# A change to a kernel

A Trainium2 kernel in raw Bass. Each change is traced through the code before it is run; then its result is given, and at the end why.

## The inputs

From the reference program:

~~~python
D_MODEL = 1024
BATCH = 1
SEQ = 256
DEPTH = 1
HG_HEADS = 4
HG_KDIM = 128
HG_VDIM = 128
HG_WIDTH = HG_HEADS * HG_KDIM
CHUNK = 32
LRU_WIDTH = 512
LRU_BLOCKS = 8
LRU_BLOCK_DIM = LRU_WIDTH // LRU_BLOCKS
CONV_WIDTH = 4
LRU_C = 8.0
D_MIX = HG_WIDTH + LRU_WIDTH
D_IN = 4 * HG_WIDTH + 2 * LRU_WIDTH
D_FF = -(-8 * D_MODEL // (3 * 256)) * 256
EPS = 1e-6
D_MIX_2 = D_MODEL
HEAD_DIM = 64
RET_WIDTH = D_MIX_2 // 2
SB_WIDTH = D_MIX_2 - RET_WIDTH
N_RET_HEADS = RET_WIDTH // HEAD_DIM
N_SB_HEADS = SB_WIDTH // HEAD_DIM
RET_CHUNK = 128
SB_BLOCK = 128
ROPE_BASE = 10000.0
IN_COLS = 4 * RET_WIDTH + 3 * SB_WIDTH
N_KEYS = 128
N_EXPERTS = N_KEYS * N_KEYS
PEER_HEADS = 8
PEER_TOPK = 16
PEER_QDIM = 256
PEER_HALF = PEER_QDIM // 2
PEER_BLOCK = 128
_drawn_inputs = setup_inputs
def setup_inputs(seed=0):
    out = dict(first_inputs(seed))
    for name, value in second_inputs(seed + 1).items():
        if name != "x":
            out[name + "_2"] = value
    return out
def setup_inputs(seed=0):
    import zlib
    import numpy as np
    out = dict(_drawn_inputs(seed))
    spreads = {}
    factors = {'hg_norm_w': 3.828,
     'lru_ba': 38.463,
     'lru_bx': 24.39,
     'sb_q_gain_2': 2.954,
     'sb_k_gain_2': 2.955,
     'ffn_norm_w': 3.146}
    for name, (base, spread) in spreads.items():
        noise = np.random.default_rng([zlib.crc32(name.encode()), seed]).standard_normal(out[name].shape)
        drawn = base * np.exp(spread * noise) if base else spread * noise
        out[name] = __import__('jax').numpy.asarray(drawn.astype(out[name].dtype))
    for name, factor in factors.items():
        out[name] = (out[name] * factor).astype(out[name].dtype)
    return out
~~~

## The kernel

This version passes the check below. Parts that the changes do not touch are left out, as marked.

~~~python
import math
from contextlib import ExitStack
import numpy as np
import concourse.bass as bass
from concourse import mybir
ALU = mybir.AluOpType
ACT = mybir.ActivationFunctionType
F32 = mybir.dt.float32
F32R = mybir.dt.float32r
U32 = mybir.dt.uint32
I32 = mybir.dt.int32
AX_X = mybir.AxisListType.X
T = 256
D = 1024
KD = D // 128
FF = 2816
NF = FF // 128
CH = 32
NCH = T // CH
LRU_C = 8.0
EPS = 1e-6
SLOTS = 16
WS = 6
NEXP = 16384
NEG = -3.0e38
VEC = {}
_at = 0
for _name, _n in (("mix", 8), ("ffn", 8), ("fin", 8), ("n1", 8), ("n2", 8), ("conv", 16), ("convb", 4), ("ba", 4),
                  ("bx", 4), ("la", 4), ("lb0", 4), ("lb1", 4), ("hgn", 1), ("retg", 4), ("sbq", 1), ("sbk", 1),
                  ("sbo", 1), ("adab", 48), ("c", 8)):
    VEC[_name] = (_at, _n)
    _at += _n
NVEC = _at
CST = {}
_at = 0
for _name, _n in (("ones", 128), ("invf", 1), ("eps", 1), ("eps2", 1), ("one", 1), ("zero", 1), ("iota", 16), ("ident", 128),
                  ("rot", 128), ("bd64", 128), ("tri", 128), ("sbm", 128), ("hgm", 128), ("fold", 32)):
    CST[_name] = (_at, _n)
    _at += _n
NCST = _at
NFIRST = CST["ident"][0]
def shape_constants():
    c = np.zeros((128, NCST), np.float32)
    def put(name, a):
        s, n = CST[name]
        c[:, s:s + n] = np.asarray(a, np.float32).reshape(128, n)
    p = np.arange(128)
    put("ident", np.eye(128))
    rot = np.zeros((128, 128))
    for m in range(128):
        if m % 64 < 32:
            rot[m + 32, m] = -1.0
        else:
            rot[m - 32, m] = 1.0
    put("rot", rot)
    put("ones", np.ones((128, 128)))
    put("bd64", (p[:, None] // 64 == p[None, :] // 64) / 64.0)
    put("tri", p[:, None] > p[None, :])
    put("sbm", p[:, None] < p[None, :])
    put("hgm", (p[:, None] // CH == p[None, :] // CH) & (p[:, None] <= p[None, :]))
    put("fold", p[:, None] % 32 == np.arange(32)[None, :])
    put("iota", np.tile(np.arange(16), (128, 1)))
    put("invf", np.float32(10000.0) ** (-(p % 32).astype(np.float32) / np.float32(32)))
    put("eps", np.full(128, EPS))
    put("eps2", np.full(128, EPS * EPS))
    put("one", np.ones(128))
    dec = np.zeros((128, 8, T), np.float32)
    rel = np.arange(T)[None, :] - p[:, None]
    for h in range(8):
        lg = np.float32(np.log1p(-(2.0 ** (-5.0 - h))))
        dec[:, h] = np.where(rel >= 0, np.exp(np.float64(lg) * np.maximum(rel, 0)) * 0.125, 0.0)
    return c, dec.reshape(128, 8 * T)
class Steps:
    def __init__(self, sem):
        self.sem, self.n, self.value = sem, 0, {}
    def up(self, name):
        self.n += 1
        assert self.value.setdefault(name, self.n) == self.n, name
        return self.sem, 1
    def at(self, name):
        return self.sem, self.value.get(name, 1)
class Blank:
    def __getattr__(self, name):
        return lambda *a, **k: self
class Lookahead:
    def __init__(self, groups):
        self.groups, self.now, self.next, self.held = groups, 0, 0, 0
# ... lines 88 to 100 left out
def build(nc, xT, vecs, cst, decay, pos, w_in, w_out, w_gu, w_down, ada, w_in2, w_out2, w_q, w_iv, w_sv, w_rv, subk, lru_w,
          peer, out):
    ctx = ExitStack()
    with ctx:
        def sb(name, n, dt=F32):
            return ctx.enter_context(nc.sbuf_tensor(name, [128, n], dt))
        def sem(name):
            return ctx.enter_context(nc.semaphore(name))
        with nc.sbuf_tensor("ring_lo", [128, SLOTS * 1024], F32R) as ring_lo, \
                nc.sbuf_tensor("skip0", [128, 2 * 1024], F32), \
                nc.sbuf_tensor("skip1", [128, 12 * 1024], F32), \
                nc.sbuf_tensor("ahi", [128, 4 * T], F32R) as ahi, nc.sbuf_tensor("alo", [128, 4 * T], F32R) as alo:
            pass
        ring_sb = sb("ring_sb", SLOTS * 1024)
        arena = sb("arena", 14 * 1024)
        subk_sb = sb("subk_sb", 2048)
        with nc.sbuf_tensor("whi_rows", [128, WS * 1024], F32) as whi_rows, nc.sbuf_tensor("x_rows", [128, 4096], F32) as x_rows:
            pass
        whi = sb("whi", WS * 1024, F32R)
        xhi = sb("xhi", 2048, F32R)
        xlo = sb("xlo", 2048, F32R)
        red = sb("red", 192)
        hT = sb("hT", 2048)
        xn = sb("xn", 2048)
        sq = sb("sq", 2048)
        cs = sb("cs", NCST)
        vv = sb("vv", NVEC)
        cosT = sb("cosT", T)
        sinT = sb("sinT", T)
        rstd = sb("rstd", 512)
        stdt = sb("stdt", 512)
        small = sb("small", 256)
        idsb = sb("idsb", 256, U32)
        halves = sb("halves", 4, U32)
        tiu = sb("tiu", 32, U32)
        bcu = sb("bcu", 16, U32)
        abu = sb("abu", 32, U32)
        pb = [ctx.enter_context(nc.psum_tensor(f"pb{i}", [128, 512], F32)) for i in range(8)]
        def blk(i, n=1024):
            return arena[:, i * 1024:i * 1024 + n]
        def v3(ap, m):
            return ap.rearrange("p (n m) -> p n m", m=m)
        def half(ap, i):
            return ap[:, i * 512:(i + 1) * 512]
        def one_(ap, h):
            return ap[:, h * T:(h + 1) * T]
        def c_(name):
            s, n = CST[name]
            return cs[:, s:s + n]
        def vc(name, j=0, n=1):
            s = VEC[name][0] + j
            return vv[:, s:s + n]
        hk = lambda k: one_(hT, k)
        xk = lambda k: one_(xn, k)
        hi_of = lambda k: one_(xhi, k)
        lo_of = lambda k: one_(xlo, k)
        ah_of = lambda j: one_(ahi, j % 4)
        al_of = lambda j: one_(alo, j % 4)
        kc = lambda k: slice(k * 128, (k + 1) * 128)
        MUL, ADD, SUB, MAX, MIN = ALU.mult, ALU.add, ALU.subtract, ALU.max, ALU.min
        LNEXP, SIGM, GELU = "natural_log_exp_and_others", "sigmoid_and_others", "gelu_and_others"
        s_x = [sem(f"s_x{i}") for i in range(4)]
        s_cst, s_cst2, s_vec, s_pos, s_sub, s_out = (sem(n) for n in ("s_cst", "s_cst2", "s_vec", "s_pos", "s_sub", "s_out"))
        s_slot = [sem(f"s_slot{i}") for i in range(SLOTS + 8)]
        s_row = [sem(f"s_row{i}") for i in range(16)]
        s_up = [sem(f"s_up{i}") for i in range(2)]
        HI, LOV, USED = (Steps(sem(n)) for n in ("s_hi_split", "s_rest_split", "s_unit_used"))
        XHI, XLO, GHI, GLO = (Steps(sem(n)) for n in ("s_x_hi", "s_x_rest", "s_glu_hi", "s_glu_rest"))
        PN, AN, VN = (Steps(sem(n)) for n in ("s_pe_norm", "s_act_norm", "s_dve_norm"))
        PH, AH, VH = (Steps(sem(n)) for n in ("s_pe_hgrn", "s_act_hgrn", "s_dve_hgrn"))
        PL, AL, VL = (Steps(sem(n)) for n in ("s_pe_lru", "s_act_lru", "s_dve_lru"))
        PG, AG, VG = (Steps(sem(n)) for n in ("s_pe_ffn", "s_act_ffn", "s_dve_ffn"))
        PM, AM, VM = (Steps(sem(n)) for n in ("s_pe_mod", "s_act_mod", "s_dve_mod"))
        PS, AS, VS = (Steps(sem(n)) for n in ("s_pe_sb", "s_act_sb", "s_dve_sb"))
        PR, AR, VR = (Steps(sem(n)) for n in ("s_pe_ret", "s_act_ret", "s_dve_ret"))
        PQ, AQ, VQ = (Steps(sem(n)) for n in ("s_pe_query", "s_act_query", "s_dve_query"))
        VT, VTI = Steps(sem("s_dve_topk")), Steps(sem("s_dve_ids"))
        AE = Steps(sem("s_act_gate"))
        VD, AD, PU = (Steps(sem(n)) for n in ("s_dve_dots", "s_act_weights", "s_pe_rows"))
        VO = Steps(sem("s_dve_out"))
        ALL = [HI, LOV, USED, XHI, XLO, GHI, GLO, PN, AN, VN, PH, AH, VH, PL, AL, VL, PG, AG, VG, PM, AM, VM, PS, AS, VS,
               PR, AR, VR, PQ, AQ, VQ, VT, VTI, AE, VD, AD, PU, VO]
        units, place, nth, before, last, groups = [], [], [], [], {}, []
        def unit(src, where=None):
            w = len([p for p in place if p >= 0]) % SLOTS if where is None else where
            u = len(units)
            units.append(src)
            place.append(w)
            before.append(last.get(w))
            nth.append(1 if before[u] is None else nth[before[u]] + 1)
            last[w] = u
            return u
        def pairs(us):
            for i in range(0, len(us), 2):
                groups.append(us[i:i + 2])
# ... lines 196 to 207 left out
        for j in range(NF + 2):
            if j < NF:
                U_gate.append(unit(w_gu[j]))
                U_up.append(unit(w_gu[NF + j]))
                groups.append([U_gate[j], U_up[j]])
            n = len(U_ada)
            for _ in range(min(48 - n, 2 + (j < 5))):
                k, c = ada_kc(len(U_ada))
                U_ada.append(unit(ada[k * 128:(k + 1) * 128, c * 1024:(c + 1) * 1024]))
            ada_at.append(range(n, len(U_ada)))
            if j >= 2:
                U_dn.append(unit(w_down[j - 2]))
                if j < NF:
                    groups.append([U_dn[j - 2]])
        groups.append(U_dn[NF - 2:])
# ... lines 223 to 230 left out
        at = len(units) + len(units) % 2
# ... lines 232 to 234 left out
        half_at = {u: i % WS for i, u in enumerate(SPLIT)}
        nsplit = {u: i for i, u in enumerate(SPLIT)}
        ada_of = {u: n for n, u in enumerate(U_ada)}
# ... lines 238 to 288 left out
        peer_halves = peer.rearrange("e (h d) -> (e h) d", h=2)
# ... lines 290 to 300 left out
        rows_at = [ring_sb[:, p * 2048:(p + 1) * 2048] for p in range(SLOTS // 2)] + [blk(6, 2048), xn[:, :]]
        rows_at += [whi_rows[:, i * 1024:(i + 2) * 1024] for i in range(0, WS, 2)] + [x_rows[:, i * 2048:(i + 1) * 2048] for i in range(2)]
        rows_at += [blk(12, 2048)]
# ... lines 304 to 311 left out
        ADDED = {"n0": 6, "n1": 6, "n2": 4}
        def Sof(c):
            return Sst[:, (c % NS) * 512:(c % NS + 1) * 512]
        def sq_slot(k):
            return 0 if k == 0 else 2 + (k - 1) % 6
        def diag(ap):
            return bass.AP(ap.tensor, ap.offset, [ap.ap[0], [256, 2], [1, 128]])
        where = {}
        row_of = {}
        def sync(e):
            for i in range(4):
                e.dma_start(half(hT, i), half(xT, i)).then_inc(s_x[i], 16)
            e.dma_start(cs[:, 0:NFIRST], cst[:, 0:NFIRST]).then_inc(s_cst, 16)
            e.dma_start(vv[:, :], vecs).then_inc(s_vec, 16)
            for u, src in enumerate(units):
                if u == 2:
                    e.dma_start(cs[:, NFIRST:], cst[:, NFIRST:]).then_inc(s_cst2, 16)
                    e.dma_start(posi, pos.to_broadcast([128, T])).then_inc(s_pos, 16)
                if u in U_f[0:2]:
                    continue
                if before[u] is not None:
                    e.wait_ge(*freed(before[u]))
                if place[u] >= SLOTS:
                    e.wait_ge(*USED.at(U_rg[3]))
                e.dma_start(slot(u), src).then_inc(s_slot[place[u]], 16)
            e.wait_ge(s_out, 64)
        def pe(e):
            freed_at = {}
            turn, ring = [0], [[0, 1, 2, 3]]
            def bank(until, i=None):
                if i is None:
                    i = ring[0][turn[0] % len(ring[0])]
                    turn[0] += 1
                if freed_at.get(i) is not None:
                    st_, name = freed_at[i]
                    e.wait_ge(*st_.at(name))
                freed_at[i] = until
                return i
            def keep_clock(n, of=None):
                b = bank(None)
                of = c_("ones") if of is None else of
                for _ in range(n):
                    e.matmul(pb[b][:, 0:128], of, of, start=True, stop=True, skip_group_check=True)
            def product(o, u, c, k, xh, xl, start, skip, fresh=False):
                if fresh:
                    e.wait_ge(*XHI.at(fresh))
                e.matmul(o, hi_w(u)[:, c], xh(k), start=start, stop=False, skip_group_check=skip)
                if fresh:
                    e.wait_ge(*XLO.at(fresh))
                e.matmul(o, hi_w(u)[:, c], xl(k), start=False, stop=False, skip_group_check=skip)
            def gemm(us, name, until, mid=None, fresh=None):
                b = bank(until)
                where[name] = b
                if fresh is not None:
                    for u in us:
                        e.wait_ge(*HI.at(u))
                    for k in range(KD):
                        for i, u in enumerate(us):
# ... lines 370 to 377 left out
                for i, u in enumerate(us):
# ... lines 379 to 388 left out
            def gemm_tok(us4, name, until, mid=None):
                bs = [bank((until[0], (until[1], tile))) for tile in range(2)]
                where[name] = bs
                for i, u in enumerate(us4):
# ... lines 393 to 404 left out
            def sums(name, keep, until):
# ... lines 406 to 409 left out
                e.matmul(pb[b][:, 0:T], c_("ones"), sq[:, 0:T], start=True, stop=False)
                for k in range(ADDED[name], KD):
                    e.wait_ge(*AN.at((name, "sq", k)))
                    mm = e.matmul(pb[b][:, 0:T], c_("ones"), one_(sq, sq_slot(k)), start=False, stop=k == KD - 1)
                mm.then_inc(*PN.up(name))
                keep_clock(keep[1]) if keep[1] else None
            def plain_sums():
                b = where["x1"] = bank((AN, "x1ln"))
                e.wait_ge(*VN.at(("x1", "part", 2)))
                e.matmul(pb[b][:, 0:T], c_("ones"), x1s[:, 0:T], start=True, stop=True).then_inc(*PN.up("x1"))
            def residual(us8, name, steps_, between):
                bs = []
                def first(i):
                    bs.append(bank((steps_, (name, 2 * i + 1))))
                    where[name, i] = bs[i]
                    for j, u in enumerate(us8[2 * i:2 * i + 2]):
# ... lines 426 to 437 left out
                for i in range(4):
                    if i == 3:
                        first(3)
                    for j, u in enumerate(us8[2 * i:2 * i + 2]):
# ... lines 442 to 459 left out
            for tile in range(2):
                b = bank((AH, ("kT", tile)), 4 + tile)
                for h in range(4):
                    tr = e.transpose(pb[b][:, h * 128:(h + 1) * 128], sf[:, h * T + tile * 128:h * T + tile * 128 + 128], c_("ident"))
# ... lines 464 to 525 left out
            def hg_norm():
                for hp in range(2):
                    b = bank((AH, ("hln", hp)), 4 + hp)
                    e.wait_ge(*AH.at(("hsq", hp)))
                    e.matmul(pb[b][:, :], c_("ones"), half(sq, hp), start=True, stop=True).then_inc(*PH.up(("hn", hp)))
            residual(U_wo, "wo", VN, hg_norm)
            sums("n1", (4, 10), (AN, ("n1", "ln")))
            def fold_sums(half_):
# ... lines 534 to 536 left out
                for q in range(4):
                    mm = e.matmul(pb[b][32 * q:32 * q + 32, 0:24], c_("fold"), red[:, 96 * half_ + q:96 * half_ + 96:4], start=True, stop=True)
# ... lines 539 to 542 left out
            for j in range(NF):
                gemm([U_gate[j], U_up[j]], ("gu", j), (VG, ("glu", j)), fresh="n1" if j == 0 else None)
                if j < 2:
                    continue
# ... lines 547 to 585 left out
            def pair_out(ws, v, h, b):
                o = (h // 2 % 2) * T
                for i, w in enumerate(ws):
                    e.matmul(pb[b][64 * i:64 * i + 64, o:o + T], v[:, (h + i) * 64:(h + i + 1) * 64], w[:, 0:T], start=True, stop=False,
                             skip_group_check=True)
                return [e.matmul(pb[b][64 * i:64 * i + 64, o + 128:o + T], v[:, 512 + (h + i) * 64:512 + (h + i + 1) * 64], w[:, T:T + 128],
                                 start=False, stop=True, skip_group_check=True) for i, w in enumerate(ws)]
            def group_sum(st_, name, src_steps, src):
# ... lines 594 to 596 left out
                e.matmul(pb[b][:, :], c_("bd64"), src, start=True, stop=True).then_inc(*PS.up(name))
# ... lines 598 to 605 left out
            def sb_weights(h):
# ... lines 607 to 610 left out
                e.matmul(pb[b][:, 0:384], c_("tri"), st[n], start=True, stop=False, skip_group_check=True)
                e.matmul(pb[b][:, 128:256], c_("ones"), st[n][:, 256:384], start=False, stop=True,
# ... lines 613 to 631 left out
            def rope_turn(name, i):
# ... lines 633 to 635 left out
                e.matmul(pb[b2][:, :], c_("rot"), half(raw, i), start=True, stop=True).then_inc(*PR.up((name, "rot", i)))
# ... lines 637 to 672 left out
            def ret_mean(i):
# ... lines 674 to 676 left out
                e.matmul(pb[b][:, :], c_("bd64"), half(yr, i), start=True, stop=True).then_inc(*PR.up(("ym", i)))
            def ret_norm(i):
# ... lines 679 to 681 left out
                e.matmul(pb[b][:, :], c_("bd64"), half(tmp, i), start=True, stop=True).then_inc(*PR.up(("yn", i)))
# ... lines 683 to 691 left out
            def first_out(i, ks, o):
                for j, u in enumerate(U_wo2[2 * i:2 * i + 2]):
# ... lines 694 to 702 left out
            def second_out(i):
                for j, u in enumerate(U_wo2[2 * i:2 * i + 2]):
                    o = pb[6 + i // 2][:, (i % 2) * 256 + j * 128:(i % 2) * 256 + j * 128 + 128]
                    for n, k in enumerate((4, 5, 6, 7, 0, 1, 2, 3)):
                        mm = e.matmul(o, slot(u)[:, kc(k)], xk(k)[:, 128:256], start=n == 0, stop=n == KD - 1)
                    mm.then_inc(*USED.up(u))
# ... lines 709 to 736 left out
            e.matmul(pb[b][:, 0:128], c_("ones"), sq[:, 0:128], start=True, stop=False)
            e.wait_ge(*AN.at(("n3", "sq", 7)))
            e.matmul(pb[b][:, 0:128], c_("ones"), one_(sq, sq_slot(7))[:, 0:128], start=False, stop=True).then_inc(*PN.up(("n3", 0)))
# ... lines 740 to 742 left out
            e.matmul(pb[b][:, 0:1], rstd[:, 0:128], c_("ident")[:, 0:1], start=True, stop=True).then_inc(*PN.up("rtok"))
            def query_tile(h, tile):
                b = where["qry", h, tile] = bank((AQ, ("qry", h, tile)))
                for k in range(KD):
                    e.wait_ge(*AN.at(("n3", "full", k, tile)))
                    for j in range(2):
                        u = U_wq[2 * h + j]
                        if k == 0 and tile == 0:
                            e.wait_ge(*landed(u))
                        mm = e.matmul(pb[b][:, j * 128:(j + 1) * 128], slot(u)[:, kc(k)], xk(k)[:, tile * 128:(tile + 1) * 128],
                                      start=k == 0 and j == 0, stop=k == KD - 1, skip_group_check=True)
                        if k == KD - 1 and tile == 1:
                            mm.then_inc(*USED.up(u))
                        elif k == KD - 1 and j == 1:
                            mm.then_inc(*PQ.up(("qry", h)))
# ... lines 758 to 765 left out
            def scores(h, tiles):
                name = (h,) if len(tiles) == 2 else (h, tiles[0])
                b = where[("SC",) + name] = bank((AQ, ("SC",) + name))
                e.wait_ge(*AQ.at(("qry",) + name))
                for i, tile in enumerate(tiles):
                    for p in range(2):
                        c = (2 * h + p) % 8
                        mm = e.matmul(pb[b][:, (2 * i + p) * 128:(2 * i + p + 1) * 128],
                                      qry[h % 2][:, p * T + tile * 128:p * T + tile * 128 + 128],
                                      sub[h // 4][:, c * 128:(c + 1) * 128], start=True, stop=True)
                mm.then_inc(*PQ.up(("SC",) + name))
            def turned(src, tile, name):
                for g in range(2):
                    b = bank((AQ, (name, g)))
                    where[name, g] = b
                    for n in range(4):
                        mm = e.transpose(pb[b][:, n * 128:(n + 1) * 128], src(4 * g + n)[:, tile * 128:(tile + 1) * 128], c_("ident"))
                    mm.then_inc(*PQ.up((name, g)))
            def gate_rows():
                for g in range(2):
                    b = bank((AQ, ("g2b", g)))
                    where["g2b", g] = b
                    for n in range(4):
                        k = 4 * g + n
                        e.wait_ge(*VQ.at(("dg", k)))
                        mm = e.matmul(pb[b][:, n * 128:(n + 1) * 128], c_("ones"), dg[:, k * 128:(k + 1) * 128], start=True, stop=True)
                    mm.then_inc(*PQ.up(("g2b", g)))
            def add_rows(i):
                for col in GR[i]:
                    tile = col // 128
                    o = rows_at[row_of[col][0]]
                    begin, end = col % 128 == 0, col % 128 == 127
                    if begin:
                        bank((VO, (tile, 0)), 4 + 2 * tile)
                        bank((VO, (tile, 1)), 5 + 2 * tile)
                    if col >= 254:
                        e.wait_ge(s_up[col - 254], 16)
                    else:
                        e.wait_ge(s_row[row_of[col][0]], row_of[col][1])
                    e.wait_ge(*AD.at(("dg", col)))
                    mm = e.matmul(pb[4 + 2 * tile][:, :], dgr[col % 8], o[:, 1024:1536], start=begin, stop=end)
                    if end:
                        mm.then_inc(*PU.up(("half", tile)))
                    e.matmul(pb[5 + 2 * tile][:, :], dgr[col % 8], o[:, 1536:2048], start=begin,
                             stop=end).then_inc(*PU.up(("row", col)))
            for p in range(2):
                b = where["first", p] = bank((VT, (0, p, "max2")))
                if p == 0:
                    e.wait_ge(s_sub, 32)
                e.wait_ge(*VQ.at(("qry", 0, 0, p)))
                e.matmul(pb[b][:, 0:128], qry[0][:, p * T:p * T + 128], sub[0][:, p * 128:(p + 1) * 128], start=True,
                         stop=True).then_inc(*PQ.up(("SC", 0, 0, p)))
            second_out(0)
            second_out(1)
            e.wait_ge(*AN.at(("n3", "full", 7, 0)))
            turned(xk, 0, ("h2t", 0))
            query_tile(1, 0)
            second_out(2)
            scores(1, (0,))
            second_out(3)
            def second_sums():
                b = where["n3", 1] = bank((AN, ("n3", "ln", 1)))
                e.wait_ge(*AN.at(("n3", "squares")))
                for k in range(KD):
                    mm = e.matmul(pb[b][:, 0:128], c_("ones"), one_(sq, k)[:, 128:256], start=k == 0, stop=k == KD - 1)
                mm.then_inc(*PN.up(("n3", 1)))
            for i in range(NB + 1):
                if i == 62:
                    keep_clock(10)
                if i:
                    add_rows(i - 1)
                if i == 2:
                    second_sums()
                if i == 7:
                    scores(2, (0,))
                if i - 1 in second_at:
                    scores(second_at[i - 1], (1,))
                if i - 1 in query_at and query_at[i - 1][1]:
                    scores(query_at[i - 1][0], (0, 1))
                if i == 6:
                    query_tile(2, 0)
                if i in second_at:
                    query_tile(second_at[i], 1)
                if i in query_at:
                    query_half(*query_at[i])
                if i == 19:
                    turned(xk, 1, ("h2t", 1))
                if i == 20:
                    gate_rows()
                if i in (30, 62):
                    turned(hk, i // 32, ("x2t", i // 32))
        def act(e):
            la = Lookahead(groups)
            def split(new):
                for u in new:
                    if nsplit[u] >= WS:
# ... lines 862 to 872 left out
            def root(name):
                e.wait_ge(*PN.at(name))
                e.activation(stdt[:, 0:T], pb[where[name]][:, 0:T], ACT.Ln, scale=1.0 / D,
                             bias=c_("eps2" if name == "n2" else "eps")).then_inc(*AN.up((name, "ln")))
# ... lines 877 to 962 left out
            for gi, (dst, bias) in enumerate(((ff, "ba"), (lf, "bx"))):
# ... lines 964 to 1006 left out
            def hg_norm():
                for hp in range(2):
                    e.wait_ge(*PH.at(("hn", hp)))
                    e.activation(half(stdt, 0), pb[4 + hp][:, :], ACT.Ln, scale=1.0 / 128, bias=c_("eps")).then_inc(*AH.up(("hln", hp)))
# ... lines 1011 to 1054 left out
            def group_rms(name, i, src, between=None):
# ... lines 1056 to 1064 left out
                e.activation(half(tmp, name[1]), pb[where[name]][:, :], ACT.Ln, bias=c_("eps")).then_inc(*AS.up((name, "ln")))
                e.wait_ge(*AS.at((name, "ln")))
                e.activation(half(tmp, name[1]), half(tmp, name[1]), ACT.Exp, scale=-0.5).then_inc(*AS.up((name, "r")))
            def sb_pair(h):
# ... lines 1069 to 1084 left out
                for g in (h, h + 1):
                    e.wait_ge(*AS.at(("exp", g)))
                    e.activation(az[g % 4], az[g % 4], ACT.Ln, bias=c_("one")).then_inc(*AS.up(("ln", g)))
# ... lines 1088 to 1127 left out
            e.activation(one_(stdt, 0), pb[where["x1"]][:, 0:T], ACT.Ln, scale=1.0 / D, bias=c_("eps")).then_inc(*AN.up("x1ln"))
# ... lines 1129 to 1166 left out
            for i in range(2):
                e.wait_ge(*PR.at(("yn", i)))
                e.activation(half(tmp, i), pb[where["yn", i]][:, :], ACT.Ln, bias=c_("eps")).then_inc(*AR.up(("yn", "ln", i)))
                e.wait_ge(*AR.at(("yn", "ln", i)))
                e.activation(half(tmp, i), half(tmp, i), ACT.Exp, scale=-0.5).then_inc(*AR.up(("yn", "r", i)))
            def n3_root(tile):
                cols = slice(tile * 128, (tile + 1) * 128)
                e.wait_ge(*PN.at(("n3", tile)))
                e.activation(stdt[:, cols], pb[where["n3", tile]][:, 0:128], ACT.Ln, scale=1.0 / D, bias=c_("eps")).then_inc(*AN.up(("n3", "ln", tile)))
# ... lines 1176 to 1191 left out
            def second_gate(ns):
                for n in ns:
                    e.wait_ge(*USED.at(U_wo2[n // 4 * 4 + 3]))
                    e.activation(gated_out[:, n * 128:(n + 1) * 128], pb[6 + n // 4][:, (n % 4) * 128:(n % 4 + 1) * 128], ACT.Copy,
                                 scale=mod[:, 16 + n:17 + n]).then_inc(*AN.up(("t1gate", n)))
# ... lines 1197 to 1199 left out
            def query_tile(h, tile):
                e.wait_ge(*(USED.at(U_wq[2 * h + 1]) if tile else PQ.at(("qry", h))))
                if h == 2:
                    e.wait_ge(*PQ.at(("SC", 4) if tile else ("SC", 0, 0, 1)))
                e.activation(v3(qry[h % 2], T)[:, :, tile * 128:(tile + 1) * 128], v3(pb[where["qry", h, tile]][:, 0:256], 128),
                             ACT.Copy).then_inc(*AQ.up(("qry", h, tile)))
# ... lines 1206 to 1213 left out
            def scores(h, tiles):
                name = (h,) if len(tiles) == 2 else (h, tiles[0])
                e.wait_ge(*PQ.at(("SC",) + name))
                for i, tile in enumerate(tiles):
                    a = e.activation(SC[tile][:, h * 256:(h + 1) * 256], pb[where[("SC",) + name]][:, i * 256:(i + 1) * 256], ACT.Copy)
                a.then_inc(*AQ.up(("SC",) + name))
# ... lines 1220 to 1225 left out
                if n == 0:
                    e.wait_ge(*AN.at("rtok"))
                e.activation(ex[:, n * 16:(n + 1) * 16], bsv, ACT.Exp, bias=nb, scale=1.0 if n else rtok,
                             accum_out=ssum).then_inc(*AE.up(n))
            def prepare(i):
                e.wait_ge(*VD.at(("dot", GR[i][-1])))
                cols = slice(GR[i].start, GR[i].stop)
                e.activation(ae[:, cols], aa[:, cols], ACT.Gelu).then_inc(*AD.up(("gelu", i)))
                e.wait_ge(*VD.at(("act", i)))
                for col in GR[i]:
                    if col >= 8:
                        e.wait_ge(*PU.at(("row", col - 8)))
                    e.activation(dgr[col % 8], c_("ident"), ACT.Copy, scale=ae[:, col:col + 1]).then_inc(*AD.up(("dg", col)))
            def finish(tile):
                for g in range(2):
                    gsl = slice(g * 512, (g + 1) * 512)
                    e.wait_ge(*VO.at((tile, "x", g)))
                    e.dma_start(out[tile * 128:(tile + 1) * 128, gsl], x2t[:, gsl]).then_inc(s_out, 16)
            e.wait_ge(*PN.at("rtok"))
            e.activation(rtok, pb[where["rtok"]][:, 0:1], ACT.Copy).then_inc(*AN.up("rtok"))
            shifted(0)
            turned(h2t[0], ("h2t", 0))
            choose(0)
            e.preload_act_table_set(GELU)
            second_gate(range(4))
            query_tile(1, 0)
            for i in range(NB + 1):
                if i in choose_at:
                    choose(choose_at[i])
                if i < NB:
                    prepare(i)
                if i == 0:
                    scores(1, (0,))
                if i == 1:
                    second_gate(range(4, 8))
                if i == 2:
                    second_squares()
                if i == 3:
                    e.preload_act_table_set(LNEXP)
                    choose(1)
                    n3_root(1)
                    e.preload_act_table_set(GELU)
                    shifted(1)
                if i == 6:
                    query_tile(2, 0)
                if i == 7:
                    scores(2, (0,))
                if i - 1 in second_at:
                    scores(second_at[i - 1], (1,))
                if i - 1 in query_at and query_at[i - 1][1]:
                    scores(query_at[i - 1][0], (0, 1))
                if i in second_at:
                    query_tile(second_at[i], 1)
                if i in query_at and query_at[i][1]:
                    query(query_at[i][0])
                if i == 19:
                    turned(h2t[1], ("h2t", 1))
                if i == 20:
                    for g in range(2):
                        e.wait_ge(*PQ.at(("g2b", g)))
# ... lines 1286 to 1294 left out
        def dve(e):
# ... lines 1296 to 1439 left out
            hgm = c_("hgm").bitcast(U32).unsqueeze(1).broadcast_to([128, 4, 128])
# ... lines 1441 to 1451 left out
                    e.tensor_copy(Sof(1), pb[b][:, :]).then_inc(*VH.up(("S", 1)))
# ... lines 1453 to 1520 left out
            e.tensor_scalar(ang, ang, c_("invf"), None, MUL).then_inc(*VR.up("ang0"))
# ... lines 1522 to 1526 left out
            for i, cc in enumerate((c1, c2, c3)):
# ... lines 1528 to 1597 left out
            sbm = c_("sbm").unsqueeze(1).broadcast_to([128, 2, 128])
# ... lines 1599 to 1666 left out
            for i, n_ in enumerate((1024, 512, 256)):
# ... lines 1668 to 1750 left out
            def second_add():
                e.wait_ge(*AN.at(("t1gate", 7)))
                h1 = v3(hT[:, :], T)[:, :, 128:256]
                e.tensor_tensor(h1, h1, v3(gated_out, 128), ADD).then_inc(*VN.up("t1"))
# ... lines 1755 to 1767 left out
            def best_of_list(n, p):
                tile, h = n // 8, n % 8
                if p == 0:
# ... lines 1771 to 1773 left out
                    e.wait_ge(*VTI.at(n - 1))
# ... lines 1775 to 1814 left out
            def first_expert():
# ... lines 1816 to 1818 left out
                e.scalar_tensor_tensor(out=idsb[:, 0:1], in0=tif[:, 0:1], scalar=128.0, in1=tif[:, 16:17], op0=MUL,
                                       op1=ADD).then_inc(*VTI.up("first"))
            def first_eight():
# ... lines 1822 to 1829 left out
                e.tensor_scalar(abu[:, 0:8], bcu[:, 0:8], 3, None, ALU.logical_shift_right).then_inc(*VT.up((0, 0, "row")))
                e.tensor_scalar(abu[:, 16:24], bcu[:, 0:8], 7, None, ALU.bitwise_and).then_inc(*VT.up((0, 0, "col")))
# ... lines 1832 to 1834 left out
                e.tensor_tensor(e4, c_("iota")[:, 0:8].unsqueeze(1).unsqueeze(1).broadcast_to([128, 2, 8, 8]),
# ... lines 1836 to 1841 left out
                e.scalar_tensor_tensor(out=idsb[:, 1:8], in0=iab[:, 1:8], scalar=128.0, in1=iab[:, 17:24], op0=MUL,
                                       op1=ADD).then_inc(*VTI.up("half"))
# ... lines 1844 to 1867 left out
                marks(n, a, b)
                numbers(n, a, b)
            def two(ap, a, b):
                return ap.rearrange("p (a s) -> p a s", a=2)[:, :, a:b]
            def marks(n, a, b):
                m, part_ = b - a, slice(a, b)
                e4 = eq[:, 0:32 * m].rearrange("p (a s m) -> p a s m", a=2, m=16)
                e.tensor_scalar(abu[:, a:b], bcu[:, part_], 4, None, ALU.logical_shift_right).then_inc(*VT.up((n, a, "row")))
                e.tensor_scalar(abu[:, 16 + a:16 + b], bcu[:, part_], 15, None, ALU.bitwise_and).then_inc(*VT.up((n, a, "col")))
                e.wait_ge(*VT.at((n, a, "col")))
                e.tensor_copy(two(abf, a, b), two(abu[:, :], a, b)).then_inc(*VT.up((n, a, "abf")))
                e.wait_ge(*VT.at((n, a, "abf")))
                e.tensor_tensor(e4, c_("iota").unsqueeze(1).unsqueeze(1).broadcast_to([128, 2, m, 16]),
                                two(abf, a, b).unsqueeze(3).broadcast_to([128, 2, m, 16]), ALU.is_equal).then_inc(*VT.up((n, a, "eq")))
            def numbers(n, a, b):
                m = b - a
                e4 = eq[:, 0:32 * m].rearrange("p (a s m) -> p a s m", a=2, m=16)
                e.wait_ge(*VT.at((n, a, "eq")))
                e.tensor_tensor(e4, e4, tif.rearrange("p (a m) -> p a m", a=2).unsqueeze(2).broadcast_to([128, 2, m, 16]),
                                MUL).then_inc(*VT.up((n, a, "pick")))
                e.wait_ge(*VT.at((n, a, "pick")))
                e.tensor_reduce(two(iab, a, b), e4, AX_X, ADD).then_inc(*VT.up((n, a, "iab")))
                e.wait_ge(*VT.at((n, a, "iab")))
                e.scalar_tensor_tensor(out=idsb[:, n * 16 + a:n * 16 + b], in0=iab[:, a:b], scalar=128.0, in1=iab[:, 16 + a:16 + b],
                                       op0=MUL, op1=ADD).then_inc(*VTI.up(n))
                if n == 15:
                    e.wait_ge(*VTI.at(n))
                    e.scalar_tensor_tensor(out=iab[:, 0:2], in0=iab[:, 14:16], scalar=128.0, in1=iab[:, 30:32], op0=MUL,
                                           op1=ADD).then_inc(*VT.up("last ids"))
                    e.wait_ge(*VT.at("last ids"))
                    e.tensor_scalar(halves[:, 0:2], iab[:, 0:2], 2.0, None, MUL).then_inc(*VTI.up("downs"))
                    e.tensor_scalar(halves[:, 2:4], iab[:, 0:2], 2.0, 1.0, MUL, ADD).then_inc(*VTI.up("ups"))
            def gates(n):
                e.wait_ge(*AE.at(n))
                e.reciprocal(ssum, ssum).then_inc(*VT.up((n, "inv")))
                e.wait_ge(*VT.at((n, "inv")))
                e.tensor_scalar(gts[:, n * 16:(n + 1) * 16], ex[:, n * 16:(n + 1) * 16], ssum, None, MUL).then_inc(*VT.up((n, "gates")))
            def dot(col):
                tile = col // 128
                s, v = row_of[col]
                o = rows_at[s][:, 0:1024]
                e.wait_ge(s_row[s], v)
                if col % 128 == 0:
                    for g in range(2):
                        e.wait_ge(*AQ.at((("h2t", tile), g)))
                e.tensor_tensor_reduce(o, o, h2t[tile], 1.0, 0.0, MUL, ADD, aa[:, col:col + 1]).then_inc(*VD.up(("dot", col)))
            def weigh(i):
                cols = slice(GR[i].start, GR[i].stop)
                e.wait_ge(*AD.at(("gelu", i)))
                e.wait_ge(*VT.at((GR[i].start // 16, "gates")))
                e.tensor_tensor(ae[:, cols], ae[:, cols], gts[:, cols], MUL).then_inc(*VD.up(("act", i)))
            def prepare(i):
                for col in GR[i]:
                    dot(col)
                    if col == GR[i][-1]:
                        weigh(i)
                    if col in piece_at:
                        piece(*piece_at[col])
            def finish(tile):
                for g in range(2):
                    gsl = slice(g * 512, (g + 1) * 512)
                    e.wait_ge(*(PU.at(("half", tile)) if g == 0 else PU.at(("row", 128 * tile + 127))))
                    e.wait_ge(*AQ.at(("g2b", g)))
                    if tile == 0 and g == 0:
                        e.wait_ge(*PQ.at(("g2b", 1)))
                    if tile:
                        e.wait_ge(*VO.at((0, "x", g)))
                    e.tensor_tensor(dg[:, gsl], pb[4 + 2 * tile + g][:, :], g2b[:, gsl], MUL).then_inc(*VO.up((tile, g)))
                    e.wait_ge(*VO.at((tile, g)))
                    e.wait_ge(*AQ.at((("x2t", tile), g)))
                    e.tensor_tensor(x2t[:, gsl], x2t[:, gsl], dg[:, gsl], ADD).then_inc(*VO.up((tile, "x", g)))
            list_head(0)
            list_head(1)
            first_expert()
            first_eight()
            first_norm()
            other_eight()
            dot(0)
            dot(1)
            gates(0)
            weigh(0)
            e.wait_ge(*VT.at((0, "best", "index2")))
            decode(0, 8, 16)
            dot(2)
            dot(3)
            weigh(1)
            best_of_list(1, 0)
            dot(4)
            best_of_list(1, 1)
            dot(5)
            weigh(2)
            second_add()
            pair_up(1)
            dot(6)
            best_first(1)
            dot(7)
            weigh(3)
            best_second(1)
            dot(8)
            second_norm()
            dot(9)
            weigh(4)
            e.wait_ge(*VT.at((1, "best", "index2")))
            marks(1, 0, 16)
            dot(10)
            numbers(1, 0, 16)
            dot(11)
            weigh(5)
            gates(1)
            for i in range(6, NB + 1):
                if i < NB:
                    prepare(i)
                if i == 13:
                    e.wait_ge(*PN.at(("n3", 1)))
                    for k in range(KD):
                        e.tensor_scalar(dg[:, k * 128:(k + 1) * 128], c_("ident"), mod[:, 40 + k:41 + k], None, MUL).then_inc(*VQ.up(("dg", k)))
                if i in (35, NB):
                    finish(0 if i == 35 else 1)
        def pool(e):
            through = (VN.at(("wo2", 0, 0)),)
            free = [(SLOTS // 2, through), (SLOTS // 2 + 7, through), (SLOTS // 2 + 6, (USED.at(U_rg[3]),))]
            free += [(place[U_wo2[2 * i]] // 2, (USED.at(U_wo2[2 * i + 1]),)) for i in range(4)]
            after = {GR[i - 1][-1]: h for i, h in second_at.items()} | {GR[i - 1][-1]: h for i, (h, j) in query_at.items() if j}
            uses = [0] * len(rows_at)
            for col in range(256):
                s, until = free.pop(0)
                uses[s] += 1
                row_of[col] = (s, 16 * uses[s])
                if col < 2:
                    e.wait_ge(*VTI.at(("first", "half")[col]))
                elif col == 8 or col % 16 == 0:
                    e.wait_ge(*VTI.at(col // 16))
                for step in until:
                    e.wait_ge(*step)
                if col >= 254:
                    if col == 254:
                        e.wait_ge(*VTI.at("ups"))
                    e.indirect_dma_start(rows_at[s][:, 0:1024], None, peer_halves,
                                         bass.IndirectOffsetOnAxis(ap=halves[:, col - 254:col - 253], axis=0)).then_inc(s_row[s], 16)
                    continue
                e.indirect_dma_start(rows_at[s], None, peer,
                                     bass.IndirectOffsetOnAxis(ap=idsb[:, col:col + 1], axis=0)).then_inc(s_row[s], 16)
                free.append((s, (PU.at(("row", col)),)))
                if col in after:
                    h = after[col]
                    p = place[U_wq[2 * h]]
                    free.append((p // 2 if p < SLOTS else SLOTS // 2 + 2 + (p - SLOTS) // 2, (USED.at(U_wq[2 * h + 1]),)))
                    if h == 7:
                        free.append((SLOTS // 2 + 1, (USED.at(U_wq[15]), AQ.at((("h2t", 1), 1)))))
            for i in range(2):
                e.indirect_dma_start(rows_at[row_of[254 + i][0]][:, 1024:2048], None, peer_halves,
                                     bass.IndirectOffsetOnAxis(ap=halves[:, 2 + i:3 + i], axis=0)).then_inc(s_up[i], 16)
        for program in (pool, pe, act, dve):
            program(Blank())
        for steps in ALL:
            steps.n = 0
        block = ctx.enter_context(nc.Block())
        @block.sync
        def _(e):
            sync(e)
        @block.gpsimd
        def _(e):
            pool(e)
        @block.scalar
# ... lines 2032 to 2039 left out
def kernel(**inputs):
# ... lines 2041 to 2059 left out
    ], axis=1)
    lw = _np.zeros((128, 8, 128), _np.float32)
    for g, w in enumerate((a["lru_wa"][0], a["lru_wx"][0])):
# ... lines 2063 to 2066 left out
    arrays = {
# ... lines 2068 to 2076 left out
        "peer": _np.concatenate([a["peer_down_2"][0], a["peer_up_2"][0]], axis=1),
# ... lines 2078 to 2080 left out
    for name, v in arrays.items():
        v = _np.ascontiguousarray(v)
        feed[f"in_{name}"] = v
        args.append(nc.dram_tensor(f"in_{name}", v.shape, _mybir.dt.from_np(v.dtype), kind="ExternalInput").ap())
# ... lines 2085 to 2088 left out
~~~

## The check

Each version is built for the chip and then run in the instruction-level simulator with its race detector on. The run must end, and the outputs must be finite and agree with the reference within bounds. A version can fail by a data race, a semaphore race, a deadlock, NaN or inf, wrong values, a read of memory that it has not written, or a refusal by the build. The simulator fills memory that was never written with NaN and refuses most reads of bytes that still belong to an earlier tile.

## Change 1, to the kernel above

~~~diff
--- before.py
+++ after.py
@@ -33,7 +33,7 @@
 NVEC = _at
 CST = {}
 _at = 0
-for _name, _n in (("ones", 128), ("invf", 1), ("eps", 1), ("eps2", 1), ("one", 1), ("zero", 1), ("iota", 16), ("ident", 128),
+for _name, _n in (("ones", 128), ("invf", 1), ("eps", 1), ("eps2", 1), ("one", 1), ("zero", 1), ("iota", 16), ("away", 1), ("ident", 128),
                   ("rot", 128), ("bd64", 128), ("tri", 128), ("sbm", 128), ("hgm", 128), ("fold", 32)):
     CST[_name] = (_at, _n)
     _at += _n
@@ -60,6 +60,7 @@
     put("hgm", (p[:, None] // CH == p[None, :] // CH) & (p[:, None] <= p[None, :]))
     put("fold", p[:, None] % 32 == np.arange(32)[None, :])
     put("iota", np.tile(np.arange(16), (128, 1)))
+    put("away", NEXP * ((p // 4 == 7) | (p // 4 == 15)))
     put("invf", np.float32(10000.0) ** (-(p % 32).astype(np.float32) / np.float32(32)))
     put("eps", np.full(128, EPS))
     put("eps2", np.full(128, EPS * EPS))
@@ -131,6 +132,7 @@
         stdt = sb("stdt", 512)
         small = sb("small", 256)
         idsb = sb("idsb", 256, U32)
+        kept, apart = sb("kept", 4, U32), sb("apart", 8, U32)
         halves = sb("halves", 4, U32)
         tiu = sb("tiu", 32, U32)
         bcu = sb("bcu", 16, U32)
@@ -163,6 +165,7 @@
         s_cst, s_cst2, s_vec, s_pos, s_sub, s_out = (sem(n) for n in ("s_cst", "s_cst2", "s_vec", "s_pos", "s_sub", "s_out"))
         s_slot = [sem(f"s_slot{i}") for i in range(SLOTS + 8)]
         s_row = [sem(f"s_row{i}") for i in range(16)]
+        s_apart = sem("s_apart")
         s_up = [sem(f"s_up{i}") for i in range(2)]
         HI, LOV, USED = (Steps(sem(n)) for n in ("s_hi_split", "s_rest_split", "s_unit_used"))
         XHI, XLO, GHI, GLO = (Steps(sem(n)) for n in ("s_x_hi", "s_x_rest", "s_glu_hi", "s_glu_rest"))
@@ -334,6 +337,9 @@
                 if place[u] >= SLOTS:
                     e.wait_ge(*USED.at(U_rg[3]))
                 e.dma_start(slot(u), src).then_inc(s_slot[place[u]], 16)
+            e.wait_ge(*VTI.at(12))
+            for i, p in enumerate((28, 60)):
+                e.dma_start(apart[0:4, 4 * i:4 * i + 3], idsb[p:p + 4, 192:195]).then_inc(s_apart, 16)
             e.wait_ge(s_out, 64)
         def pe(e):
             freed_at = {}
@@ -1890,6 +1896,9 @@
                 e.wait_ge(*VT.at((n, a, "iab")))
                 e.scalar_tensor_tensor(out=idsb[:, n * 16 + a:n * 16 + b], in0=iab[:, a:b], scalar=128.0, in1=iab[:, 16 + a:16 + b],
                                        op0=MUL, op1=ADD).then_inc(*VTI.up(n))
+                if n == 12:
+                    e.wait_ge(*VTI.at(n))
+                    e.tensor_scalar(kept[:, 0:3], idsb[:, 192:195], c_("away"), None, ADD).then_inc(*VTI.up("kept"))
                 if n == 15:
                     e.wait_ge(*VTI.at(n))
                     e.scalar_tensor_tensor(out=iab[:, 0:2], in0=iab[:, 14:16], scalar=128.0, in1=iab[:, 30:32], op0=MUL,
@@ -1991,7 +2000,7 @@
             uses = [0] * len(rows_at)
             for col in range(256):
                 s, until = free.pop(0)
-                uses[s] += 1
+                uses[s] += 3 if col in range(192, 195) else 1
                 row_of[col] = (s, 16 * uses[s])
                 if col < 2:
                     e.wait_ge(*VTI.at(("first", "half")[col]))
@@ -2004,6 +2013,18 @@
                         e.wait_ge(*VTI.at("ups"))
                     e.indirect_dma_start(rows_at[s][:, 0:1024], None, peer_halves,
                                          bass.IndirectOffsetOnAxis(ap=halves[:, col - 254:col - 253], axis=0)).then_inc(s_row[s], 16)
+                    continue
+                if col in range(192, 195):
+                    i = col - 192
+                    if i == 0:
+                        e.wait_ge(*VTI.at("kept"))
+                        e.wait_ge(s_apart, 32)
+                    e.indirect_dma_start(rows_at[s], None, peer, bass.IndirectOffsetOnAxis(ap=kept[:, i:i + 1], axis=0),
+                                         bounds_check=NEXP - 1, oob_is_err=False).then_inc(s_row[s], 16)
+                    for j, p in enumerate((28, 60)):
+                        e.indirect_dma_start(rows_at[s][p:p + 4], None, peer,
+                                             bass.IndirectOffsetOnAxis(ap=apart[0:4, 4 * j + i:4 * j + i + 1], axis=0)).then_inc(s_row[s], 16)
+                    free.append((s, (PU.at(("row", col)),)))
                     continue
                 e.indirect_dma_start(rows_at[s], None, peer,
                                      bass.IndirectOffsetOnAxis(ap=idsb[:, col:col + 1], axis=0)).then_inc(s_row[s], 16)
~~~

### Trace

1. The hunks in order.
 - `CST` gains "away", 1 column, ahead of "ident". `NFIRST` goes from 149 to 150 and `NCST` from 949 to 950.
 - `put("away", ...)` stores 16384 on partitions 28..31 and 60..63, and 0 elsewhere.
 - New SBUF: `kept` [128,4] U32 and `apart` [128,8] U32.
 - New semaphore `s_apart`.
 - `sync`: after the units loop, it waits on list 12 and issues two DMAs from `idsb` into `apart`.
 - `numbers`: for n == 12, an add writes `kept` and raises `VTI` "kept".
 - `pool`: `uses[s]` grows by 3 for columns 192..194.
 - `pool`: those columns get one bounded gather into all of `rows_at[s]` and two 4-partition gathers, then `continue`.

2. Constants. `c_` reads offsets from `CST`, so the later names move by one column together. "ident" now starts at byte 600, a multiple of 4. `shape_constants` sizes its array by `NCST`, and the loads `cs[:, 0:NFIRST]` and `cs[:, NFIRST:]` still meet. "away" lies in the first load beside "iota" and "invf", which the vector program already reads. The `s_cst` wait in that program is among the lines left out. `NEXP` is defined above the function. The values reach at most 16383 + 16384 = 32767, below 2^24, so the engine's fp32 arithmetic is exact.

3. Space.
 - ring 65536, arena 57344, subk 8192, whi 24576, xhi/xlo 16384, red 768, hT/xn/sq 24576: 197376 bytes.
 - cs 3800, vv 576, cosT/sinT 2048, rstd/stdt 4096, small 1024, idsb 1024: 12568.
 - kept 16, apart 32, halves 16, tiu 128, bcu 64, abu 128: 384.
 - Total 210328. The Trainium skill's SBUF page gives about 208 KiB, which is 212992. About 2.6 KB remain, and the growth is 52 bytes.

4. `kept`. For n = 12, a = 0 and b = 16, the write goes to `idsb[:, 192:208]` and raises `VTI` 12. The new lines wait on `VTI.at(n)`, read `idsb[:, 192:195]` and add a [128,1] fp32 scalar. Input, output and scalar are all SBUF at partition 0, which is legal for the vector engine. Could "kept" disturb `VTI` counts? `Steps.value` is keyed by name and filled in the blank pass, so 13, 14, 15, "downs" and "ups" each move by one at every waiter. `best_of_list` waits on `VTI.at(n - 1)` by name as well. The pool waits on "kept" before the first gather that uses it. Closed.

5. `apart`. `e.wait_ge(*VTI.at(12))` precedes both DMAs. With i = 0, `idsb[28:32, 192:195]` goes to `apart[0:4, 0:3]`. With i = 1, `idsb[60:64, 192:195]` goes to `apart[0:4, 4:7]`. The destinations are disjoint. The pool reads `apart[0:4, 4*j+i]`: columns 0,1,2 for j = 0 and 4,5,6 for j = 1, all written. The wait is `s_apart >= 32`, the sum of both full increments, so neither DMA alone can meet it. Nothing else writes `idsb` columns 192..194 afterwards.

6. Can sync reach the new wait in time? It must first issue every unit. The query units are needed for the lists of tile 0 (n up to 7), well before list 12, so every `freed` wait that a query unit depends on is behind list 7. The pool blocks on `s_apart` only at column 192, and `VTI` 12 was already required there. The lines that place the last units are left out, but no printed line makes a unit depend on column 192 or later. No cycle is seen. The final `s_out` wait is unaffected.

7. Does the `continue` drop an entry of `after`? `after` keys are the ends of groups ahead of `second_at` and `query_at`. Tile 1 of heads 0 to 2 must be scored before lists 8 to 10, and heads 3 to 7 are scored for both tiles before lists 3 to 7, all ahead of column 192. The lines setting those dicts are left out. A lost entry would matter only if a key lay in 192..194, which the list order makes implausible. The ordinary `free.append` is repeated inside the branch.

8. Row semaphores. Suppose slot s had uses 20 before column 192. Then uses becomes 23 and `row_of[192] = (s, 368)`. The three gathers add 16 each: 320 + 48 = 368. `dot` and `add_rows` both wait for 368. Could an earlier completion fill the count? Every earlier use of s was consumed before the slot was freed (`PU.at(("row", col))`), and no wait names 336 or 352. The DMA page warns about two in-flight DMAs sharing a semaphore; here only the sum of all is awaited, so the wait is met by full completion of the three.

9. Values. Lanes 28..31 and 60..63 of the first gather carry indices of at least 16384, past `bounds_check=NEXP - 1`, with `oob_is_err=False`. Those lanes are meant to be left alone, and the small gathers supply the right rows: partition 28 + r takes `apart[r]`, which is `idsb[28 + r]`. The result would be correct if the lanes are skipped.

10. Is there order among the three gathers? The first names `rows_at[s]` as destination, all 128 partitions and 2048 columns. The others name `rows_at[s][p:p + 4]`, the same bytes on partitions 28..31 and 60..63. Between them stands no wait; the loop over j follows the first call directly. The Trainium skill's DMA page says two DMAs through the same engine are not ordered, and only the completion semaphore orders writes. So the declared destinations overlap in 8 partitions, unordered. At run time only the data in `kept` keeps the first gather off those rows. Whether the race detector counts the declared access pattern or only rows that land is not shown by any printed line. Counted by pattern, column 192 is a write-write overlap at once. The two small gathers are disjoint from each other.

11. Weighing. Steps 2 to 9 close space, counts, indices, operand legality and progress. The open place is step 10: a whole-tile write followed without a wait by writes into part of the same tile, apart only through runtime indices. An instruction-level detector is likely to take the destination pattern as written, which gives a data race at column 192 on every schedule. If it follows skipped lanes, the version should end with correct values. The forecast leans narrowly to the race.

Verdict before the run: it fails with a data race (chance of passing: 46 in 100).

### Result

The version failed with a data race.

~~~text
RaceCondition: Single-core race (core 0)
WRITE(arena) without proper synchronization with prior op WRITE(arena) that updates s_row8 to 256, but this WRITE only waited on s_row8 >= 240. Both are SDMA packets (numbered per (queue, engine) ring, over the whole run, in the order their producers registered them): prior is packets on SWDGE queue 0 (qPoolDynamic) engines 0,1,2,3,4,5,6,7,8,9,10,11,12,13,14,15 (#192 on engine 0); current is packets on SWDGE queue 0 (qPoolDynamic) engines 0,1,2,3 (#193 on engine 0): the two DMAs spray these bytes over their engines differently (or the simulator does not know which engine moves which byte of on [cut]
Prior Instruction I-1239 :  PL DMACopy out=[dt.float32@arena_set+6144:[[14336, 128], [1, 2048]]] in=[dt.float32@in_peer_set:[[2048, 16384], [1, 2048]], dt.uint32@kept_set:[[4, 128], [1, 1]], R[Pool_val_16383_1237]] queue=qPoolDynamic mode=Copy oob_is_err=False cce_op=AluOpType.bypass single_packet=False ant_dge_precooked=False  update:S[s_row8]+=16
Current Instruction I-1242 :  PL DMACopy out=[dt.float32@arena_set+407552:[[14336, 4], [1, 2048]]] in=[dt.float32@in_peer_set:[[2048, 16384], [1, 2048]], dt.uint32@apart_set:[[8, 4], [1, 1]], R[Pool_last_index_1240]] queue=qPoolDynamic mode=Copy oob_is_err=True cce_op=AluOpType.bypass single_packet=False ant_dge_precooked=False  update:S[s_row8]+=16
~~~

## Trying a fix

Step 10 found it. On `s_row8` the whole-tile gather from `kept` raises the count to 256, while the gather from `apart` at partition 28 has waited only for 240. The small gathers need a wait for the first one's full increment, 256 here.

~~~diff
--- before.py
+++ after.py
@@ -2022,4 +2022,5 @@
                     e.indirect_dma_start(rows_at[s], None, peer, bass.IndirectOffsetOnAxis(ap=kept[:, i:i + 1], axis=0),
                                          bounds_check=NEXP - 1, oob_is_err=False).then_inc(s_row[s], 16)
+                    e.wait_ge(s_row[s], 16 * (uses[s] - 2))
                     for j, p in enumerate((28, 60)):
                         e.indirect_dma_start(rows_at[s][p:p + 4], None, peer,
~~~

`uses[s]` already includes all three gathers, so the new count is the first gather's end: 256 on slot 8, with 288 left for the consumers. Both small gathers are issued after that wait and touch disjoint partitions, so the overlap is ordered. Nothing that the first gather needs follows the wait, so no cycle arises. The remaining risk is a second fault hidden behind the race, such as the treatment of skipped lanes or of the four-partition gathers. Chance of passing: 86 in 100.

The patched version passed the check.

The run confirms that the added wait for the large gather orders the overlap, that the build makes progress and that the values agree; the patched version was not run on a chip. The patch cures the reported race and keeps all three gathers. It gives up the large gather's overlap with the small ones, and Pool issues later gathers only after the wait. Another mend, not tried here, would split the large gather into the row ranges between the small ones.

## Why change 1 failed

The Trainium skill's DMA page decides the case: one engine and queue do not order a later DMA's write after an earlier one's, and the page's way to order them is a wait for the full completion increment. Before the change each of columns 192 to 194 had one full-row gather, and `PU.at(("row", col))` held back the slot's next one. Chip harm is unclear: `bounds_check=NEXP - 1, oob_is_err=False` is meant to skip exactly the shared rows. If a chip leaves those rows unwritten, the added wait separates no writes that collide there.

The trace in hindsight. Step 10 decided it: "Between them stands no wait". The failing run settles the doubt left there: the detector counts the destination pattern as written, not the rows that land. Step 8's "20" was only a supposition; slot 8 really starts from 15 uses. Steps 2, 6 and 7 lean on left-out lines. The pass of the patched version bears out the progress of step 6 and, in the simulator, the values of step 9. Step 7's "implausible" stays a guess, since `second_at` and `query_at` are not printed; the pass shows only that no harm came of it.

To carry over. When one gather is split into several that share a destination tile, compare the destination patterns as written: rows skipped by a bounds check still count as written for this checker, so overlapping gathers must be ordered, for example by a completion wait between them.
